# A change to a kernel

A Trainium2 kernel in raw Bass. Each change is traced through the code before it is run; then its result is given, and at the end why.

## The inputs

From the reference program:

~~~python
D_MODEL = 1024
BATCH = 1
SEQ = 512
DEPTH = 1
D_CONV = D_MODEL
CONV_A_WIDTH = 31
D_RNN = 1536
N_RNN_HEADS = 16
RNN_HEAD_DIM = D_RNN // N_RNN_HEADS
CONV_B_WIDTH = 4
LRU_C = 8.0
D_FF = 4 * D_MODEL
EPS = 1e-6
SPLITS = (D_CONV, D_CONV, D_RNN, D_RNN, D_MODEL, D_MODEL)
D_IN = sum(SPLITS)
DEPTH_2 = 2
N_A_LAYERS = DEPTH_2 // 2
N_B_LAYERS = DEPTH_2 - N_A_LAYERS
HGRN_EXPAND = 128
HGRN_HEADS = D_MODEL // HGRN_EXPAND
HGRN_DK = HGRN_EXPAND
HGRN_DV = D_MODEL // HGRN_HEADS
HGRN_CHUNK = 64
MLA_HEADS = 16
MLA_NOPE = 128
MLA_ROPE = 64
MLA_V = 128
MLA_Q_LORA = 256
MLA_KV_LORA = 256
ROPE_THETA = 10000.0
QBLOCK = 128
D_FF_2 = 4 * D_MODEL
_drawn_inputs = setup_inputs
def setup_inputs(seed=0):
    out = dict(first_inputs(seed))
    for name, value in second_inputs(seed + 1).items():
        if name != "x":
            out[name + "_2"] = value
    return out
def setup_inputs(seed=0):
    import zlib
    import numpy as np
    out = dict(_drawn_inputs(seed))
    spreads = {}
    factors = {'g_mix': 4.281,
     'conv_a_b': 2.858,
     'ln_g': 5.279,
     'ln_b': 6.024,
     'b_rg_a': 8.0,
     'b_rg_x': 8.0,
     'g_mlp': 2.754,
     'hgrn_norm_2': 3.411,
     'hgrn_g_norm_2': 4.615,
     'mla_norm_2': 8.0,
     'mla_q_norm_2': 8.0,
     'kv_in_norm_2': 8.0,
     'kv_norm_2': 8.0,
     'final_norm_2': 8.806,
     'mlp_norm_2': 3.877}
    for name, (base, spread) in spreads.items():
        noise = np.random.default_rng([zlib.crc32(name.encode()), seed]).standard_normal(out[name].shape)
        drawn = base * np.exp(spread * noise) if base else spread * noise
        out[name] = __import__('jax').numpy.asarray(drawn.astype(out[name].dtype))
    for name, factor in factors.items():
        out[name] = (out[name] * factor).astype(out[name].dtype)
    return out
~~~

## The kernel

This version passes the check below. Parts that the changes do not touch are left out, as marked.

~~~python
from contextlib import ExitStack
import numpy as np
import concourse.bass as bass
from concourse import mybir
P = 128
T = 512
TB = T // P
D = 1024
KD = D // P
D_RNN = 1536
RT = D_RNN // P
TAPS_A = 31
TAPS_B = 4
HEADS_H = 8
HEADS_M = 16
NOPE, ROPE = 128, 64
LORA = 256
D_FF = 4096
Q_FF = D_FF // 4
SCALE = float(NOPE + ROPE) ** -0.5
LEVELS = (64, 32, 16, 8, 4, 2, 1)
Y_BANKS = (4, 5, 6, 0, 1, 2, 3, 4)
BO_BANKS = (6, 7, 0, 1)
EPS = 1e-6
# ... lines 25 to 27 left out
ALU = mybir.AluOpType
ACT = mybir.ActivationFunctionType
AX = mybir.AxisListType.X
VECTOR_WIDTHS = [
# ... lines 32 to 37 left out
COLUMN = {}
# ... lines 39 to 42 left out
N_COLUMNS = _at
CHUNKS = [("ug", 8), ("xb", 6), ("sb", 4), ("gb", 6), ("sa", 4), ("bandya", 8), ("bo", 8), ("wo", 4),
          ("mlp0", 32), ("hg", 16), ("hwo", 4), ("mlp1", 32), ("kvq", 4), ("att", 8), ("mwo", 8),
          ("mlp2", 32)]
FIRST = {}
# ... lines 48 to 51 left out
N_CHUNKS = _at
MASK_COLUMNS = len(LEVELS) * 64 + P
BAND = [(0, 0), (1, 0), (0, 1), (1, 1), (2, 1), (1, 2), (2, 2)]
def build_program(nc, a, out):
    ctx = ExitStack()
    with ctx:
        top = [nc.sbuf_base + (-nc.sbuf_base) % 32]
        def place(name, shape, dt, at=None):
            size = int(np.prod(shape[1:])) * (1 if dt == U8 else 4)
            where = top[0] if at is None else at
            if at is None:
                top[0] += size + (-size) % 32
            return nc.alloc_sbuf_tensor_at(name, list(shape), dt, offset=where), where
        def sem(name):
            return ctx.enter_context(nc.semaphore(name))
        raw, _ = place("raw", [P, 2, 2048], F32)
        w_hi, _ = place("w_hi", [P, 2, 2048], F32R)
        w_lo, _ = place("w_lo", [P, 2, 2048], F32R)
# ... lines 70 to 75 left out
        X, _ = place("X", [P, KD, T], F32)
        XH, a_xh = place("XH", [P, KD, T], F32R)
        XL, _ = place("XL", [P, KD, T], F32R)
        S = top[0]
        TILE = T * 4
        x_tm, _ = place("x_tm", [P, TB, D], F32, S)
        CO, _ = place("CO", [P, KD, T], F32, S)
        LR, _ = place("LR", [P, 6, T], F32, S)
        MH, _ = place("MH", [P, KD, T], F32R, S)
        V, _ = place("V", [P, RT, T], F32, S + 8 * TILE)
        VGH, _ = place("VGH", [P, RT, T], F32R, S + 8 * TILE)
        G, _ = place("G", [P, RT, T], F32, S + 20 * TILE)
        VGL, _ = place("VGL", [P, RT, T], F32R, S + 20 * TILE)
        XBR_MORE = RT * 4 * 4
        XBR, _ = place("XBR", [P, RT, 4 + T], F32, S + 20 * TILE)
        SBG, _ = place("SBG", [P, KD, T], F32, S + 32 * TILE + XBR_MORE)
        ML, _ = place("ML", [P, KD, T], F32R, S + 32 * TILE + XBR_MORE)
        GA, _ = place("GA", [P, KD, T], F32, S + 40 * TILE + XBR_MORE)
        M, _ = place("M", [P, KD, T], F32, S + 40 * TILE + XBR_MORE)
        PAD = TAPS_A - 1
        UP, _ = place("UP", [P, 2, PAD + T], F32, a_tmp + 2 * TILE)
        VH, _ = place("VH", [P, 3, T], F32R, a_tmp)
        VL, _ = place("VL", [P, 3, T], F32R, a_tmp + 3 * TILE)
        assert a_rst == a_tmp + 4 * TILE
        at_end = S + 48 * TILE + XBR_MORE
        FH, _ = place("FH", [P, KD, T], F32R, S)
        FL, _ = place("FL", [P, KD, T], F32R, S + KD * TILE)
        base = S
        OH, _ = place("OH", [P, KD, T], F32R, base)
        OL, _ = place("OL", [P, KD, T], F32R, base + 8 * TILE)
# ... lines 106 to 120 left out
        AH, _ = place("AH", [P, HEADS_M, T], F32R, a_xh)
        AL, _ = place("AL", [P, HEADS_M, T], F32R, S)
        base = S + 16 * TILE
        KN, _ = place("KN", [P, 4, T], F32, base)
        QN, _ = place("QN", [P, 4, T], F32, base + 4 * TILE)
        VT, _ = place("VT", [P, TB, 512], F32, base + 8 * TILE)
        TRIANGLE = TB * (TB + 1) // 2 * P
        PM, _ = place("PM", [P, 2, TRIANGLE], F32, base + 12 * TILE)
        PT, _ = place("PT", [P, TRIANGLE], F32, base + 17 * TILE)
        QR, _ = place("QR", [P, 4, T], F32, base + 20 * TILE)
        KR, _ = place("KR", [P, T], F32, base + 24 * TILE)
# ... lines 132 to 135 left out
        CKH, _ = place("CKH", [P, 2, T], F32R, base + 28 * TILE)
        CKL, _ = place("CKL", [P, 2, T], F32R, base + 30 * TILE)
        CQH, _ = place("CQH", [P, 2, T], F32R, a_tmp)
        CQL, _ = place("CQL", [P, 2, T], F32R, a_tmp + 2 * TILE)
        CQ, _ = place("CQ", [P, 8, T], F32, S + 8 * TILE)
        CK, _ = place("CK", [P, 8, T], F32, S)
# ... lines 142 to 146 left out
        ps = ctx.enter_context(nc.psum_tensor("ps", [P, 8, T], F32))
# ... lines 148 to 150 left out
        halves = sem("halves")
# ... lines 152 to 158 left out
        S_ = {}
        def s_(name):
            if name not in S_:
                S_[name] = sem(name)
            return S_[name]
# ... lines 164 to 171 left out
        def att(name, value):
            return s_(taken_over[name][0]), value + taken_over[name][1]
# ... lines 174 to 181 left out
        def signals(n, what):
            if kind_of[n] == "norm":
                if what in ("hi", "lo"):
                    return 0 if n == "n_fin1" else KD
                return 1 if what in ("ln", "inv") else KD
            if kind_of[n] == "scaled":
                if what in ("hi", "lo"):
                    return KD
                return 0 if n in ("n_hg", "n_mla") else {"sq": KD, "add": KD - 1, "mean": 1, "ln": 1, "inv": 1}[what]
            if kind_of[n] == "small":
                return 1 if what in ("mean", "ln", "inv") else 2
            return {"mlp": {"t": 4 + 32, "sq": 32, "fh": 32, "fl": 4 + 32, "dn": 4 + 32}, "sum": {"x": 4 + KD}}[kind_of[n]][what]
        def sig(n, what):
            return s_(kind_of[n] + "_" + what)
        def at(n, what, value):
            stages = kinds[kind_of[n]]
            return sig(n, what), value + sum(signals(m, what) for m in stages[:stages.index(n)])
        def half_at(c, j=1):
            return 2 * c + (5 + j)
        def col(name, k=0, n=1):
            return vec[:, COLUMN[name] + k:COLUMN[name] + k + n]
        def dcol(name, k):
            return vec[:, bass.ds(k + COLUMN[name], 1)]
        def w8(t, s, n):
            v = t[:, s].rearrange("p (k n) -> p k n", k=8)
            return [v[:, k, n * P:(n + 1) * P] for k in range(8)]
        def w1(t, s, kt):
            v = t[:, s, 0:kt * P].rearrange("p (k n) -> p k n", k=kt)
            return [v[:, k] for k in range(kt)]
        def rows(b):
            return slice(b * (b + 1) // 2 * P, (b + 1) * (b + 2) // 2 * P)
        def y_half(n):
            return y_tm[:, n % TB, n // TB * 512:n // TB * 512 + 512]
        class Count:
            def __init__(self, eng, name):
                self.eng, self.sem, self.at = eng, s_(name), 0
            def put(self, instruction):
                instruction.then_inc(self.sem, 1)
                self.at = self.at + 1
                return self.at
            def wait(self, value=None):
                self.eng.wait_ge(self.sem, self.at if value is None else value)
        def inverse_act(act, n, width, dst=None):
            act.activation(rst[:, 0], ps[:, 7], ACT.Ln, bias=col("eps"), scale=1.0 / width).then_inc(sig(n, "ln"), 1)
            act.wait_ge(*at(n, "ln", 1))
            act.activation(rst[:, 1] if dst is None else dst, rst[:, 0], ACT.Exp, scale=-0.5)\
                .then_inc(sig(n, "inv"), 1)
        def norm_act(act, n, ready, split=True, first=None):
            for k in range(KD):
                act.wait_ge(*ready(k))
                if k >= 4:
                    act.wait_ge(*at(n, "mean", k - 3))
# ... lines 234 to 242 left out
        def norm_pe(pe, n):
            for k in range(KD):
                pe.wait_ge(*at(n, "sq", k + 1))
                pe.matmul(ps[:, 7], ones[:], tmp[:, k % 4], start=k == 0, stop=k == KD - 1)\
                    .then_inc(sig(n, "mean"), 1)
        def norm_dve(dve, n, gain, off=0, split=True, invert=True):
            if invert:
                dve.wait_ge(*at(n, "inv", 1))
            for k in range(KD + 1):
                if k < KD:
                    if split and k >= 2:
                        dve.wait_ge(*at(n, "lo", k - 1))
                    dve.scalar_tensor_tensor(tmp[:, 2 + k % 2] if split else X[:, k], X[:, k],
                                             col(gain, off + k), rst[:, 1], ALU.mult, ALU.mult)\
                        .then_inc(sig(n, "t"), 1)
                if split and k >= 1:
                    dve.wait_ge(*at(n, "hi", k))
                    dve.tensor_tensor(XL[:, k - 1], tmp[:, 2 + (k - 1) % 2], XH[:, k - 1].bitcast(F32),
                                      ALU.subtract).then_inc(sig(n, "lo"), 1)
        def scaled_act(act, n, k, ready, gain, off=0, xh=XH):
            act.wait_ge(*ready)
            act.activation(xh[:, k], X[:, k], ACT.Copy, scale=col(gain, off + k)).then_inc(sig(n, "hi"), 1)
        def square_act(act, n, k):
            if k >= 4:
                act.wait_ge(*at(n, "add", k - 4 + (k == 4)))
            act.activation(tmp[:, k % 4], X[:, k], ACT.Square).then_inc(sig(n, "sq"), 1)
        def rest_act(act, n):
            act.wait_ge(*at(n, "mean", 1))
            inverse_act(act, n, D)
        def scaled_dve(dve, n, k, gain, off=0, xh=XH, xl=XL):
            dve.wait_ge(*at(n, "hi", k + 1))
            dve.scalar_tensor_tensor(xl[:, k], X[:, k], col(gain, off + k), xh[:, k].bitcast(F32), ALU.mult,
                                     ALU.subtract).then_inc(sig(n, "lo"), 1)
        def square_dve(dve, n, k):
            if k == 0:
                return
            dve.wait_ge(*at(n, "sq", k + 1))
            if k >= 2:
                dve.wait_ge(*at(n, "add", k - 1))
            dve.tensor_tensor(rst[:, 0], rst[:, 0] if k >= 2 else tmp[:, 0], tmp[:, k % 4], ALU.add)\
                .then_inc(sig(n, "add"), 1)
        def squares_pe(pe, n):
            pe.wait_ge(*at(n, "add", KD - 1))
            pe.matmul(ps[:, 7], ones[:], rst[:, 0], start=True, stop=True).then_inc(sig(n, "mean"), 1)
        block = ctx.enter_context(nc.Block())
        @block.sync
        def _(sp):
# ... lines 290 to 295 left out
            def slot_free(c):
                sp.wait_ge(lo_done, c + 1)
            def load8(c, s, w, col0, row0=0, waited=False):
                if not waited:
                    slot_free(c)
                v = raw[:, s].rearrange("p (k n) -> p k n", k=8)
                for h in range(2):
                    sp.dma_start(v[:, 4 * h:4 * h + 4],
                                 w[bass.ds(row0 + 512 * h, 512), bass.ds(col0, 256)]
                                 .rearrange("(k p) n -> p k n", p=P)).then_inc(raw_in[s], 16)
            def load1(c, s, w, col0, kt):
                slot_free(c)
                v = raw[:, s, 0:kt * P].rearrange("p (k n) -> p k n", k=kt)
                for h in range(2):
                    sp.dma_start(v[:, h * kt // 2:(h + 1) * kt // 2],
                                 w[h * kt * P // 2:(h + 1) * kt * P // 2, bass.ds(col0, P)]
                                 .rearrange("(k p) n -> p k n", p=P)).then_inc(raw_in[s], 16)
            w_in = a["w_in"]
            def load_pairs(stage, iters, col0):
                c = FIRST[stage]
                with sp.Fori(0, iters) as i:
                    for s in range(2):
                        load8(2 * i + c + s, s, w_in, i * 512 + 256 * s + col0)
# ... lines 319 to 361 left out
            def load_mlp(c, up, down):
                with sp.Fori(0, 4) as q:
                    with sp.Fori(0, 2) as i:
                        for s in range(2):
                            load8(8 * q + 2 * i + c + s, s, up, q * Q_FF + i * 512 + 256 * s)
                    with sp.Fori(0, 2) as i:
                        for s in range(2):
                            load8(8 * q + 2 * i + c + 4 + s, s, down, i * 512 + 256 * s, q * Q_FF)
# ... lines 370 to 418 left out
            for b, (ready, n) in enumerate((("y_act", 3), ("y_dve", 3), ("y_act", 4), ("y_dve", 4))):
                sp.wait_ge(s_(ready), n)
                sp.dma_start(out[0, b * P:(b + 1) * P], y_tm[:, b]).then_inc(out_done, 16)
            sp.wait_ge(out_done, 16 * TB)
# ... lines 423 to 425 left out
            def split_lo(c, s):
                pool.wait_ge(hi_done, c + 1)
                pool.tensor_tensor(w_lo[:, s], raw[:, s], w_hi[:, s].bitcast(F32), ALU.subtract)\
                    .then_inc(lo_done, 1)
# ... lines 430 to 440 left out
        def _(act):
            def split_hi(c, s):
                act.wait_ge(raw_in[s], 16 * (c - s) + 32)
                act.wait_ge(halves, 2 * c + 2)
                act.activation(w_hi[:, s], raw[:, s], ACT.Copy).then_inc(hi_done, 1)
            for k in range(KD):
                act.wait_ge(s_("x_turned"), k + 1)
# ... lines 448 to 454 left out
            def four_columns(stage, i, dst, func, bias, off=0):
                c = FIRST[stage]
                for j in range(4):
                    act.wait_ge(halves, half_at(2 * i + c + j // 2, j % 2))
                    act.activation(dst[:, bass.ds(4 * i + j, 1), off:off + T], ps[:, j:j + 1], func,
                                   bias=dcol("b_in", 4 * i + bias + j)).then_inc(ev, 1)
                    if j % 2:
                        split_hi(2 * i + c + j // 2 + 2, j // 2)
            def columns(stage, iters, dst, func, bias, off=0):
                with act.Fori(0, iters) as i:
                    four_columns(stage, i, dst, func, bias, off)
# ... lines 466 to 477 left out
            def gelu_act(g):
                for j in range(3):
                    if g:
                        act.wait_ge(s_("gb_g"), 3 * g - 2 + j)
                    act.wait_ge(ev, 4 + 36 + 3 * g + j + 1)
                    act.activation(ps[:, 4 + j], G[:, 3 * g + j], ACT.Square).then_inc(s_("gb_zz"), 1)
                for j in range(3):
                    act.wait_ge(s_("gb_p"), 3 * g + j + 1)
                    act.activation(ps[:, 4 + j], ps[:, 4 + j], ACT.Tanh, scale=0.7978845608028654)\
                        .then_inc(s_("gb_th"), 1)
# ... lines 488 to 557 left out
            def sum_act(st, chunks, n, gain, off=0, xh=XH):
                per = KD // chunks
                for k in range(KD):
                    if k % per == 0:
                        split_hi(FIRST[st] + k // per + 2, k // per % 2)
                    scaled_act(act, n, k, at(st, "x", k + 5), gain, off, xh)
                    square_act(act, n, k)
                rest_act(act, n)
            def mlp_act(n, after):
                c = FIRST[n]
                def up(q):
                    with act.Fori(0, 2) as i:
                        for j in range(4):
                            act.wait_ge(*at(n, "t", 8 * q + 4 * i + j + 5))
                            act.activation(FH[:, bass.ds(4 * i + j, 1)], tmp[:, j % 2:j % 2 + 1], ACT.Square)\
                                .then_inc(sig(n, "fh"), 1)
                            if j % 2:
                                split_hi(8 * q + 2 * i + c + j // 2 + 2, j // 2)
# ... lines 576 to 590 left out
            def after_mlp0(k):
                act.wait_ge(*at("mlp0", "dn", 28 + k + 1))
                act.activation(XH[:, k], X[:, k], ACT.Copy, scale=small[:, 48 + k:49 + k]).then_inc(sig("n_hg", "hi"), 1)
                if k >= 2:
                    act.wait_ge(s_("f_add"), max(2 * k - 4, 2))
                act.activation(tmp[:, k % 2], X[:, k], ACT.Square).then_inc(s_("f_sq"), 1)
                act.activation(tmp[:, 2 + k % 2], X[:, k], ACT.Square, scale=col("g_final", k)).then_inc(s_("f_sq"), 1)
# ... lines 598 to 607 left out
            def gates_act(h, before=True):
                act.wait_ge(s_("h_q0"), h + 1)
                act.activation(HSG[:, 0], HZ[:], ACT.Sigmoid).then_inc(s_("hq_sg"), 1)
                act.wait_ge(s_("h_f0"), h + 1)
                act.activation(HF[:], HF[:], ACT.Sigmoid).then_inc(s_("hf_sg"), 1)
                split_hi(2 * h + c + 2, 0)
            def out_gate_act(h, n):
                act.wait_ge(s_("h_g0"), h + 1)
                act.activation(HSG[:, 1], HGATE[:, n], ACT.Sigmoid).then_inc(s_("hg_sg"), 1)
            def decays_act(h, n):
                act.wait_ge(s_("hf_done"), h + 1)
                act.activation(HF[:], HF[:], ACT.Ln).then_inc(s_("h_ln"), 1)
                act.wait_ge(s_("h_scan"), h + 1)
                act.activation(HEB[:, n], HF[:], ACT.Exp).then_inc(s_("h_eb"), 1)
                act.wait_ge(s_("h_kd_arg"), h + 1)
                act.activation(HKD[:, n], HKD[:, n], ACT.Exp).then_inc(s_("h_kd_e"), 1)
                for l in range(len(LEVELS)):
                    act.wait_ge(s_("h_arg"), 14 * h + 2 * l + 2)
                    act.activation(HE[:, l], HE[:, l], ACT.Exp).then_inc(s_("h_e"), 1)
                split_hi(2 * h + c + 3, 1)
            def values_act(h, n):
                act.wait_ge(s_("h_vt"), h + 1)
                act.activation(HV[:, n].rearrange("p b v -> p (b v)"), ps[:, 3], ACT.Copy).then_inc(s_("h_v"), 1)
# ... lines 631 to 662 left out
            def after_mlp1(k):
                scaled_act(act, "n_mla", k, at("mlp1", "dn", 28 + k + 1), "mla_norm_2")
                square_act(act, "n_kv", k)
# ... lines 666 to 672 left out
            def small_squares(n, W):
                for k in range(2):
                    act.wait_ge(*at(n, "c", k + 1))
                    act.activation(W[:, 4 + k], W[:, k], ACT.Square).then_inc(sig(n, "sq"), 1)
            def small_rest(n, W, hi):
                act.wait_ge(*at(n, "mean", 1))
                inverse_act(act, n, LORA, W[:, 6])
                for k in range(2):
                    act.wait_ge(*at(n, "t", k + 1))
                    act.activation(hi[:, k], W[:, 2 + k], ACT.Copy).then_inc(sig(n, "hi"), 1)
# ... lines 683 to 691 left out
            with act.Fori(0, 4) as i:
# ... lines 693 to 706 left out
                def exps(h):
                    for b in range(TB):
                        act.wait_ge(*att("a_nmax", 16 * i + 4 * h + b + 1))
                        act.wait_ge(*att("a_pt", 16 * i + 4 * h + b + 1))
                        act.activation(PM[:, h % 2, rows(b)], ps[:, b, 0:(b + 1) * P], ACT.Exp,
                                       bias=small[:, 100 + b:101 + b], scale=SCALE,
                                       accum_out=small[:, 104 + b:105 + b]).then_inc(att("a_exp", 0)[0], 1)
                def turned(h):
                    for b in range(TB):
                        act.wait_ge(*att("a_pt", 16 * i + 4 * h + b + 9))
                        act.wait_ge(*att("a_pv", 4 * i + h + 1))
                        act.activation(PT[:, rows(b)], ps[:, 4 + b % 2, 0:(b + 1) * P], ACT.Copy).then_inc(att("a_ptc", 0)[0], 1)
                def out_hi(h):
                    act.wait_ge(*att("a_pv", 4 * i + h + 2))
                    act.activation(AH[:, bass.ds(4 * i + h, 1)], ps[:, 6:7], ACT.Copy).then_inc(att("ah_done", 0)[0], 1)
# ... lines 722 to 728 left out
            def after_mlp2(k):
                act.wait_ge(*at("mlp2", "dn", 28 + k + 1))
                if k >= 4:
                    act.wait_ge(s_("y_add"), max(k - 4, 1))
                act.activation(tmp[:, k % 4], X[:, k], ACT.Square).then_inc(s_("y_sq"), 1)
                act.activation(X[:, k], X[:, k], ACT.Copy, scale=col("final_norm_2", k)).then_inc(s_("y_gain"), 1)
# ... lines 735 to 746 left out
        def _(dve):
# ... lines 748 to 777 left out
            dve.tensor_scalar(e, ch, 2.0, None, ALU.mult).then_inc(s_("ch_done"), 1)
            dve.wait_ge(*at("n_mix", "lo", KD))
            dve.memset(UP[:, :, 0:PAD], 0.0).then_inc(s_("pads"), 1)
            dve.wait_ge(s_("pads"), 2)
# ... lines 782 to 810 left out
            for i in range(3):
                for k in range(TAPS_B):
                    for j in range(4):
# ... lines 814 to 824 left out
                        else:
                            dve.wait_ge(part, 12 * i + 4 * (k - 1) + j + 1)
                            dve.scalar_tensor_tensor(dst, src, w, acc, ALU.mult, ALU.add)\
                                .then_inc(part if k < TAPS_B - 1 else s_("v_done"), 1)
            dve.wait_ge(s_("v_done"), RT)
            conv_a(3)
# ... lines 831 to 865 left out
            def gate_input(i):
                for j in range(3):
                    dve.tensor_scalar(VH[:, j:j + 1], V[:, bass.ds(3 * i + j, 1)], 1.0, None, ALU.mult).then_inc(s_("vh_done"), 1)
                for j in range(3):
                    dve.wait_ge(s_("vh_done"), 3 * i + j + 1)
                    dve.tensor_tensor(VL[:, j:j + 1], V[:, bass.ds(3 * i + j, 1)], VH[:, j:j + 1].bitcast(F32),
                                      ALU.subtract).then_inc(s_("vl_done"), 1)
# ... lines 873 to 876 left out
            for k in range(KD):
                dve.wait_ge(s_("uh_done"), k + 1)
                dve.tensor_tensor(XL[:, k], CO[:, k], XH[:, k].bitcast(F32), ALU.subtract).then_inc(s_("ul_done"), 1)
            def group(i, last=False):
                tiles = [(j, bass.ds(3 * i + j, 1), 3 * i + j + 1) for j in range(3)]
                dve.wait_ge(halves, half_at(2 * i + c))
# ... lines 883 to 934 left out
            def residual(n, c, per, banks_free, m, after):
# ... lines 936 to 938 left out
                for k in range(KD):
                    dve.wait_ge(halves, half_at(c + k // 2, k % 2) if per == 2 else half_at(c + k))
                    dve.tensor_tensor(X[:, k], X[:, k], ps[:, k % 4], ALU.add).then_inc(xs, 1)
                    if k:
# ... lines 943 to 947 left out
            def mlp_dve(n, after):
                c = FIRST[n]
                def up(q):
                    with dve.Fori(0, 2) as i:
                        for j in range(4):
                            f = 8 * q + 4 * i + j
                            t, t2 = tmp[:, j % 2:j % 2 + 1], tmp[:, 2 + j % 2:3 + j % 2]
                            dve.wait_ge(halves, half_at(8 * q + 2 * i + c + j // 2, j % 2))
                            dve.wait_ge(*at(n, "fl", f + 3))
                            dve.scalar_tensor_tensor(t, ps[:, j:j + 1], 0.0, rst[:, 1:2], ALU.max, ALU.mult)\
                                .then_inc(sig(n, "t"), 1)
                            dve.wait_ge(*at(n, "t", f + 5))
                            dve.tensor_tensor(t2, t, t, ALU.mult).then_inc(sig(n, "sq"), 1)
                            dve.wait_ge(*at(n, "sq", f + 1))
                            dve.wait_ge(*at(n, "fh", f + 1))
                            dve.tensor_tensor(FL[:, bass.ds(4 * i + j, 1)], t2, FH[:, bass.ds(4 * i + j, 1)].bitcast(F32),
                                              ALU.subtract).then_inc(sig(n, "fl"), 1)
# ... lines 965 to 977 left out
                after(KD - 1)
            def sum_scaled(st, per, banks_free, n, gain, off=0, xh=XH, xl=XL):
                m = n[2:]
                dve.sem_inc(sig(m, "fl"), 4)
                dve.sem_inc(sig(m, "t"), 4)
                def after(k):
                    scaled_dve(dve, n, k, gain, off, xh, xl)
                    square_dve(dve, n, k)
                residual(st, FIRST[st], per, banks_free, m, after)
                dve.wait_ge(*at(n, "inv", 1))
# ... lines 988 to 992 left out
            def after_mlp0(k):
                dve.wait_ge(*at("n_hg", "hi", k + 1))
                dve.scalar_tensor_tensor(XL[:, k], X[:, k], small[:, 48 + k:49 + k], XH[:, k].bitcast(F32), ALU.mult,
                                         ALU.subtract).then_inc(sig("n_hg", "lo"), 1)
                if k == 0:
                    return
                for n, acc in enumerate((HZ, HF)):
                    dve.wait_ge(s_("f_sq"), 2 * k + n + 1)
                    if k >= 2:
                        dve.wait_ge(s_("f_add"), 2 * (k - 2) + n + 1)
                    dve.tensor_tensor(acc[:], acc[:] if k >= 2 else tmp[:, 2 * n], tmp[:, 2 * n + k % 2], ALU.add)\
                        .then_inc(s_("f_add"), 1)
            dve.wait_ge(s_("f_gain"), 1)
            mlp_dve("mlp0", after_mlp0)
            dve.memset(HP[:], 0.0).then_inc(s_("h_ready"), 1)
            dve.wait_ge(consts_in, 32 + 32)
# ... lines 1009 to 1028 left out
            def gates_dve(h):
                dve.wait_ge(halves, half_at(2 * h + c, 1))
                dve.tensor_tensor(HZ[:], ps[:, 0], HR[:], ALU.mult).then_inc(s_("h_q0"), 1)
                dve.tensor_tensor(HF[:], ps[:, 1], HR[:], ALU.mult).then_inc(s_("h_f0"), 1)
            def levels_dve(h):
                for l in range(len(LEVELS) + 1):
# ... lines 1035 to 1038 left out
                    if l == 0:
                        dve.copy_predicated(HP[:], masks[:, 7 * 256:9 * 256], ps[:, 6]).then_inc(s_("h_g_free"), 1)
                    else:
                        m = LEVELS[l - 1]
                        dve.copy_predicated(
# ... lines 1044 to 1046 left out
            def decays_dve(h, n):
# ... lines 1048 to 1061 left out
                b4 = b.rearrange("p (c t) -> p c t", t=P)
                last = b4[:, :, P - 1:P].to_broadcast([P, TB, P])
                dve.tensor_tensor(HKD[:, n].rearrange("p (c t) -> p c t", t=P), last, b4, ALU.subtract)\
                    .then_inc(s_("h_kd_arg"), 1)
                for l, m in enumerate(LEVELS):
                    bv = b.rearrange("p (g u t) -> p g u t", u=2, t=m)
                    ev = HE[:, l].rearrange("p (g u t) -> p g u t", u=2, t=m)
# ... lines 1069 to 1071 left out
            def rest_dve(h, n):
                dve.wait_ge(halves, half_at(2 * h + c + 1, 1))
                dve.tensor_tensor(HVF[:], ps[:, 3], HR[:], ALU.mult).then_inc(s_("h_vf"), 1)
                dve.tensor_tensor(HGATE[:, n], ps[:, 2], HR[:], ALU.mult).then_inc(s_("h_g0"), 1)
            def decayed_dve(h, n):
# ... lines 1077 to 1080 left out
                dve.tensor_tensor(HKD[:, n], HKD[:, n], HK[:], ALU.mult).then_inc(s_("h_kd"), 1)
                for l, m in enumerate(LEVELS):
                    ev = HE[:, l].rearrange("p (g u t) -> p g u t", u=2, t=m)
                    qv = HQ[:].rearrange("p (g u t) -> p g u t", u=2, t=m)
# ... lines 1085 to 1088 left out
            def head_dve(h, n, more=True):
# ... lines 1090 to 1098 left out
                for b_ in range(3):
                    st = ps[:, 7, b_ * P:(b_ + 1) * P]
                    if b_ == 0:
                        dve.tensor_copy(HS[:, 0], st).then_inc(s_("h_s"), 1)
                    else:
                        dve.wait_ge(s_("h_s"), 3 * h + b_)
                        dve.scalar_tensor_tensor(HS[:, b_], HS[:, b_ - 1], HEB[:, n, b_ * P + P - 1:b_ * P + P], st,
# ... lines 1106 to 1131 left out
            def after_mlp1(k):
                scaled_dve(dve, "n_mla", k, "mla_norm_2")
                square_dve(dve, "n_kv", k)
            mlp_dve("mlp1", after_mlp1)
            for k in range(KD):
                scaled_dve(dve, "n_kv", k, "kv_in_norm_2", 0, XH2, XL2)
            dve.wait_ge(*at("n_kv", "inv", 1))
            c = FIRST["kvq"]
            def small_copy(n, W, bank, ready):
                for k in range(2):
                    dve.wait_ge(halves, ready[k])
                    dve.tensor_tensor(W[:, k], ps[:, bank + k], rst[:, 1], ALU.mult).then_inc(sig(n, "c"), 1)
            def small_norm_dve(n, W, gain, hi, lo):
                dve.wait_ge(*at(n, "inv", 1))
                for k in range(2):
                    dve.scalar_tensor_tensor(W[:, 2 + k], W[:, k], col(gain, k), W[:, 6], ALU.mult, ALU.mult)\
                        .then_inc(sig(n, "t"), 1)
                for k in range(2):
                    dve.wait_ge(*at(n, "hi", k + 1))
                    dve.tensor_tensor(lo[:, k], W[:, 2 + k], hi[:, k].bitcast(F32), ALU.subtract).then_inc(sig(n, "lo"), 1)
            small_copy("cq", CQ, 4, [half_at(c), half_at(c + 1)])
            small_copy("ckv", CK, 0, [half_at(c + 2, 0), half_at(c + 2, 1)])
# ... lines 1154 to 1165 left out
            small_norm_dve("ckv", CK, "kv_norm_2", CKH, CKL)
            dve.wait_ge(*at("ckv", "lo", 2))
            dve.wait_ge(*at("cq", "lo", 2))
            dve.sem_inc(att("al_done", 0)[0], 1)
            with dve.Fori(0, 4) as i:
# ... lines 1171 to 1178 left out
                def row_max(h):
                    for b in range(TB):
                        t = 16 * i + 4 * h + b
                        dg = ps[:, b, b * P:(b + 1) * P]
                        dve.wait_ge(*att("a_qk", t + 1))
                        dve.tensor_tensor(dg, dg, neg_t[:], ALU.add).then_inc(att("a_mask", 0)[0], 1)
                        dve.wait_ge(*att("a_mask", t + 1))
                        dve.tensor_reduce(small[:, 96 + b:97 + b], ps[:, b, 0:(b + 1) * P], AX, ALU.max)\
                            .then_inc(att("a_max", 0)[0], 1)
                        dve.wait_ge(*att("a_max", t + 1))
                        dve.tensor_scalar(small[:, 100 + b:101 + b], small[:, 96 + b:97 + b], -SCALE, None, ALU.mult)\
                            .then_inc(att("a_nmax", 0)[0], 1)
                def scale_rows(h):
                    for b in range(TB):
                        t = 16 * i + 4 * h + b
                        dve.wait_ge(*att("a_exp", t + 5))
                        dve.reciprocal(small[:, 108 + b:109 + b], small[:, 104 + b:105 + b]).then_inc(att("a_rs", 0)[0], 1)
                        dve.wait_ge(*att("a_rs", t + 1))
                        dve.tensor_scalar(PM[:, h % 2, rows(b)], PM[:, h % 2, rows(b)], small[:, 108 + b:109 + b], None,
                                          ALU.mult).then_inc(att("a_pm", 0)[0], 1)
# ... lines 1199 to 1208 left out
            def after_mlp2(k):
                if k == 0:
                    return
                dve.wait_ge(s_("y_sq"), k + 1)
                if k >= 2:
                    dve.wait_ge(s_("y_add"), k - 1)
                dve.tensor_tensor(rst[:, 0], rst[:, 0] if k >= 2 else tmp[:, 0], tmp[:, k % 4], ALU.add)\
                    .then_inc(s_("y_add"), 1)
            mlp_dve("mlp2", after_mlp2)
            dve.wait_ge(s_("y_inv"), 2)
            for n in range(1, 2 * TB, 2):
# ... lines 1220 to 1223 left out
        def _(pe):
            pe.sem_inc(halves, 4)
            pe.wait_ge(ident_in, 16)
            for k in range(KD):
# ... lines 1228 to 1232 left out
                mm.then_inc(s_("x_turned"), 1)
            def product(dst, his, los, xh, xl, start=True, stop=True):
                n = len(his)
                for k in range(n):
                    pe.matmul(dst, his[k], xh[k], start=start and k == 0, stop=False)
                    pe.matmul(dst, his[k], xl[k], start=False, stop=False)
                    mm = pe.matmul(dst, los[k], xh[k], start=False, stop=stop and k == n - 1)
                return mm
            def product_x(dst, his, los, xh, xl, start=True, stop=True):
                n = len(his)
                for k in range(n):
                    pe.matmul(dst, xh[k], his[k], start=start and k == 0, stop=False)
                    pe.matmul(dst, xh[k], los[k], start=False, stop=False)
                    mm = pe.matmul(dst, xl[k], his[k], start=False, stop=stop and k == n - 1)
                return mm
            def tiles(t, n=KD, first=0):
                return [t[:, first + k] for k in range(n)]
            def chunk_in(c):
                pe.wait_ge(lo_done, c + 3)
            def half8(s, n, bank, xh, xl):
                product(ps[:, bank], w8(w_hi, s, n), w8(w_lo, s, n), tiles(xh), tiles(xl)).then_inc(halves, 1)
            def pair(s, bank, xh, xl, ready=None):
                h = [w8(w_hi, s, n) for n in range(2)]
                l = [w8(w_lo, s, n) for n in range(2)]
                for k in range(KD):
                    if ready is not None:
                        pe.wait_ge(*ready(k))
                    for n in range(2):
                        dst = ps[:, bank + n]
                        pe.matmul(dst, h[n][k], xh[:, k], start=k == 0, stop=False)
                        pe.matmul(dst, h[n][k], xl[:, k], start=False, stop=False)
                        mm = pe.matmul(dst, l[n][k], xh[:, k], start=False, stop=k == KD - 1)
                        if k == KD - 1:
                            mm.then_inc(halves, 1)
            pe.wait_ge(consts_in, 32)
            norm_pe(pe, "n_mix")
            def plain(c, iters, ev, xh, xl, ready=None):
                with pe.Fori(0, iters) as i:
                    for j in range(2):
                        chunk_in(2 * i + c + j)
                        pe.wait_ge(*ev(4 * i + 2 * j + 2))
                        if j == 0 and ready is not None:
                            pair(0, 0, xh, xl, ready)
                        else:
                            half8(j, 0, 2 * j, xh, xl)
                            half8(j, 1, 2 * j + 1, xh, xl)
            def z_bank(first):
                return lambda v: (s_("z_evac"), v + first)
            plain(FIRST["ug"], 4, z_bank(0), XH, XL, lambda k: at("n_mix", "lo", k + 1))
            plain(FIRST["xb"], 3, z_bank(16), XH, XL)
            plain(FIRST["sb"], 2, z_bank(28), XH, XL)
# ... lines 1284 to 1289 left out
            for i in range(2):
                for j in range(2):
                    chunk_in(2 * i + c + j)
                    pe.wait_ge(s_("z_evac"), 48 + 4 * i + 2 * j + 2)
                    half8(j, 0, 2 * j, XH, XL)
                    half8(j, 1, 2 * j + 1, XH, XL)
                if i == 0:
                    pe.wait_ge(s_("xc_add"), KD - 1)
                    pe.matmul(ps[:, 7], ones[:], rst[:, 0], start=True, stop=True).then_inc(s_("var_mm"), 1)
            c = FIRST["bandya"]
            pe.wait_ge(s_("ln_inv"), 1)
            pe.wait_ge(s_("z_evac"), 4 + 56)
            pe.wait_ge(s_("gb_g"), RT)
            def band_ya(i, banks_free=None):
                chunk_in(2 * i + c)
                pe.wait_ge(s_("vl_done"), 3 * i + 3)
                if banks_free is not None:
                    pe.wait_ge(*banks_free)
                for gate in range(2):
                    for o in range(3):
                        ks = [n for n, (r, q) in enumerate(BAND) if q == o]
                        wt = [[t[:, 0, (7 * gate + n) * P:(7 * gate + n + 1) * P] for n in ks] for t in (w_hi, w_lo)]
                        mm = product(ps[:, 3 * gate + o], wt[0], wt[1],
                                     [VH[:, BAND[n][0]] for n in ks], [VL[:, BAND[n][0]] for n in ks])
                    mm.then_inc(halves, 1)
                chunk_in(2 * i + c + 1)
                pe.wait_ge(s_("ma_done"), 2 * i + 2)
                pair(1, 6, XH, XL, lambda k: (s_("ul_done"), k + 1))
            band_ya(0)
            with pe.Fori(1, 4) as i:
                band_ya(i, (s_("lru_r"), 3 * i))
            def single(c, kt, ev, xh, xl, banks=(0, 1, 2, 3), ready=None):
                with pe.Fori(0, 2) as i:
                    for j in range(4):
                        chunk_in(4 * i + c + j)
                        pe.wait_ge(*ev(4 * i + j + 1))
                        h, l = w1(w_hi, j % 2, kt), w1(w_lo, j % 2, kt)
                        for k in range(kt):
                            if ready is not None and j == 0:
                                pe.wait_ge(*ready(k))
                            mm = product(ps[:, banks[j]], [h[k]], [l[k]], [xh[:, k]], [xl[:, k]],
                                         start=k == 0, stop=k == kt - 1)
                            if k in (kt // 2 - 1, kt - 1):
                                mm.then_inc(halves, 1)
            pe.wait_ge(s_("ma_done"), 2 + KD)
            single(FIRST["bo"], RT, lambda v: (s_("yb_evac"), v), VGH, VGL, BO_BANKS, lambda k: (s_("vg_lo"), k + 1))
            plain(FIRST["wo"], 2, lambda v: at("wo", "x", v), MH, ML, lambda k: (s_("ml_done"), k + 1))
            def mlp_pe(n, xh, xl):
                c = FIRST[n]
                def up(q, i, first=False):
                    for j in range(2):
                        chunk_in(8 * q + 2 * i + c + j)
                        pe.wait_ge(*at(n, "dn", 8 * q + 2 * j + 2))
                        pe.wait_ge(*at(n, "t", 8 * q + 4 * i + 2 * j + 2))
                        if first and j == 0:
                            pair(0, 0, xh, xl, lambda k: at("n_" + n, "lo", k + 1))
                            squares_pe(pe, "n_" + n)
                        else:
                            half8(j, 0, 2 * j, xh, xl)
                            half8(j, 1, 2 * j + 1, xh, xl)
                def down(q):
                    with pe.Fori(0, 2) as i:
                        for j in range(2):
                            chunk_in(8 * q + 2 * i + c + 4 + j)
                            if j:
                                pe.wait_ge(*at(n, "t", 8 * q + 12))
                            pe.wait_ge(*at(n, "dn", 8 * q + 4 * i + 2 * j + 2))
                            if j == 0:
                                pe.wait_ge(*at(n, "t", 8 * q + 10))
                                pair(0, 0, FH, FL, lambda k: at(n, "fl", 8 * q + 5 + k))
                            else:
                                half8(1, 0, 2, FH, FL)
                                half8(1, 1, 3, FH, FL)
                up(0, 0, first=True)
                up(0, 1)
                down(0)
                with pe.Fori(1, 4) as q:
                    with pe.Fori(0, 2) as i:
                        up(q, i)
                    down(q)
            mlp_pe("mlp0", XH, XL)
            c = FIRST["hg"]
            def gates_pe(h):
                chunk_in(2 * h + c)
                pair(0, 0, XH, XL, lambda k: at("n_hg", "lo", k + 1))
            def rest_pe(h):
                chunk_in(2 * h + c + 1)
                pair(1, 2, XH, XL)
            def turn_values(h):
                pe.wait_ge(s_("h_vf"), h + 1)
                for b in range(TB):
                    mm = pe.transpose(ps[:, 3, b * P:(b + 1) * P], HVF[:, b * P:(b + 1) * P], ident[:])
                mm.then_inc(s_("h_vt"), 1)
            def head_pe(h, n, more=True):
                if more:
                    pe.wait_ge(s_("h_q0"), h + 1)
                    pe.wait_ge(s_("h_f0"), h + 1)
                    gates_pe(h + 1)
                pe.wait_ge(s_("h_t1"), h + 1)
                pe.wait_ge(s_("h_qk"), 14 * h + 14)
                for b in range(TB):
                    t = slice(b * P, (b + 1) * P)
                    mm = pe.matmul(ps[:, 6, t], HK[:, t], HQ[:, t], start=True, stop=True)
                mm.then_inc(s_("h_g"), 1)
                for l, m in enumerate(LEVELS):
                    if l >= 2:
                        pe.wait_ge(s_("h_g_free"), 8 * h + l)
# ... lines 1397 to 1418 left out
                for b in range(TB):
                    t = slice(b * P, (b + 1) * P)
                    mm = pe.matmul(ps[:, 6, t], HV[:, n, b], HP[:, t], start=True, stop=b == 0)
                    if b:
# ... lines 1423 to 1427 left out
                pe.matmul(ps[:, 7], ones[:], tmp[:, 0], start=True, stop=True).then_inc(s_("h_mean"), 1)
            pe.wait_ge(*at("mlp0", "dn", 34))
            gates_pe(0)
            pe.wait_ge(s_("f_add"), 2 * (KD - 1))
            pe.matmul(ps[:, 7], ones[:], HZ[:], start=True, stop=True).then_inc(s_("f_sums"), 1)
            pe.matmul(ps[:, 6], ones[:], HF[:], start=True, stop=True).then_inc(s_("f_mm"), 2)
            pe.wait_ge(*at("mlp0", "dn", 36))
            rest_pe(0)
            turn_values(0)
# ... lines 1437 to 1440 left out
            head_pe(7, 1, more=False)
            plain(FIRST["hwo"], 2, lambda v: at("hwo", "x", v), OH, OL, lambda k: (s_("ho_done"), k + 1))
            mlp_pe("mlp1", XH, XL)
            c = FIRST["kvq"]
            def one_tile(c, s, bank, xh, xl, ready=None):
                chunk_in(c)
                h, l = w1(w_hi, s, 8), w1(w_lo, s, 8)
                for k in range(KD):
                    if ready is not None:
                        pe.wait_ge(*ready(k))
                    mm = product(ps[:, bank], [h[k]], [l[k]], [xh[:, k]], [xl[:, k]], start=k == 0, stop=k == KD - 1)
                    if k in (KD // 2 - 1, KD - 1):
                        mm.then_inc(halves, 1)
            def small_norm_pe(n, W):
                for k in range(2):
                    pe.wait_ge(*at(n, "sq", k + 1))
                    mm = pe.matmul(ps[:, 7], ones[:], W[:, 4 + k], start=k == 0, stop=k == 1)
                mm.then_inc(sig(n, "mean"), 1)
            one_tile(c, 0, 4, XH, XL, lambda k: at("n_mla", "lo", k + 1))
            one_tile(c + 1, 1, 5, XH, XL)
            squares_pe(pe, "n_kv")
            chunk_in(c + 2)
            pe.wait_ge(*at("mlp1", "dn", 36))
            pair(0, 0, XH2, XL2, lambda k: at("n_kv", "lo", k + 1))
            small_norm_pe("cq", CQ)
            one_tile(c + 3, 1, 2, XH2, XL2)
# ... lines 1467 to 1471 left out
            c = FIRST["att"]
            pe.wait_ge(*at("cq", "lo", 2))
            pe.sem_inc(att("a_pt", 0)[0], 8)
            pe.sem_inc(att("a_pv", 0)[0], 1)
            with pe.Fori(0, 4) as i:
                def part(t, s, at, k, step, n):
                    return [t[:, s, at + q * step:at + q * step + n] for q in range(k)]
                chunk_in(2 * i + c)
                pe.wait_ge(*att("a_exp", 16 * i + 4))
                for h in range(4):
                    mm = product(ps[:, h], part(w_hi, 0, h * P, 2, 512, P), part(w_lo, 0, h * P, 2, 512, P),
                                 tiles(CQH, 2), tiles(CQL, 2))
                mm.then_inc(halves, 1)
                for h in range(2):
                    mm = product(ps[:, 4 + h], part(w_hi, 0, 1024 + h * P, 2, 256, P),
                                 part(w_lo, 0, 1024 + h * P, 2, 256, P), tiles(CQH, 2), tiles(CQL, 2))
                mm.then_inc(halves, 1)
                chunk_in(2 * i + c + 1)
                for h in range(4):
                    if h == 0:
                        pe.wait_ge(*at("ckv", "lo", 2))
                    pe.wait_ge(*att("qn_done", 4 * i + h + 1))
                    mm = product(ps[:, h], part(w_hi, 1, h * P, 2, 512, P), part(w_lo, 1, h * P, 2, 512, P),
                                 tiles(CKH, 2), tiles(CKL, 2))
                    if h == 0:
# ... lines 1497 to 1502 left out
                for b in range(TB):
                    if b == 2:
                        pe.wait_ge(*att("qr_done", 2 * i + 2))
                    mm = product_x(ps[:, 4 + b], part(w_hi, 1, 1024, 2, 512, 512), part(w_lo, 1, 1024, 2, 512, 512),
                                   [CKH[:, k, b * P:(b + 1) * P] for k in range(2)],
                                   [CKL[:, k, b * P:(b + 1) * P] for k in range(2)])
                mm.then_inc(halves, 1)
                def scores(h):
                    r = slice(ROPE * (h % 2), ROPE * (h % 2) + ROPE)
                    for b in range(TB):
                        n = (b + 1) * P
                        pe.wait_ge(*att("a_exp", 16 * i + 4 * h + b + 1))
                        pe.matmul(ps[:, b, 0:n], QN[:, h, b * P:n], KN[:, h, 0:n], start=True, stop=False)
                        pe.matmul(ps[:, b, 0:n], QR[r, h // 2, b * P:n], KR[r, 0:n], start=False, stop=True)\
                            .then_inc(att("a_qk", 0)[0], 1)
                def turn(h):
                    for b in range(TB):
                        t = 16 * i + 4 * h + b
                        pe.wait_ge(*att("a_pm", t + 1))
                        pe.wait_ge(*att("a_ptc", t + 1))
                        for j in range(b + 1):
                            mm = pe.transpose(ps[:, 4 + b % 2, j * P:(j + 1) * P],
                                              PM[:, h % 2, rows(b)][:, j * P:(j + 1) * P], ident[:])
                        mm.then_inc(att("a_pt", 0)[0], 1)
                def weigh(h):
                    pe.wait_ge(*att("al_done", 4 * i + h + 1))
                    for b in range(TB):
                        pe.wait_ge(*att("a_ptc", 16 * i + 4 * h + b + 3))
                        for j in range(b + 1):
                            mm = pe.matmul(ps[:, 6, b * P:(b + 1) * P], VT[:, j, h * P:(h + 1) * P],
                                           PT[:, rows(b)][:, j * P:(j + 1) * P], start=j == 0, stop=j == b)
                    mm.then_inc(att("a_pv", 0)[0], 1)
# ... lines 1535 to 1537 left out
                for h in range(4):
                    if h < 3:
                        scores(h + 1)
                    turn(h)
                    weigh(h)
            pe.wait_ge(*att("al_done", 1 + HEADS_M))
            single(FIRST["mwo"], 16, lambda v: at("mwo", "x", v), AH, AL)
            mlp_pe("mlp2", XH2, XL2)
            def turn_back(n):
                if Y_BANKS[n] < 4:
                    pe.wait_ge(*at("mlp2", "dn", 33 + Y_BANKS[n]))
                for j in range(4):
                    k = 4 * (n // TB) + j
                    pe.wait_ge(s_("y_gain"), k + 1)
                    mm = pe.transpose(ps[:, Y_BANKS[n], j * P:(j + 1) * P], X[:, k, n % TB * P:(n % TB + 1) * P], ident[:])
                mm.then_inc(s_("y_turned"), 1)
# ... lines 1554 to 1563 left out
def level_masks():
    s, t = np.arange(P)[:, None], np.arange(P)[None, :]
    out = [((s // (2 * m) == t // (2 * m)) & (s % (2 * m) < m))[:, np.arange(P) % (2 * m) >= m] for m in LEVELS]
    return np.ascontiguousarray(np.concatenate(out + [s == t], axis=1).astype(np.float32))
def rotary():
    half = ROPE // 2
    inv_freq = np.float32(10000.0) ** (-np.arange(half, dtype=np.float32) / np.float32(half))
    ang = (np.arange(T, dtype=np.float32)[:, None] * inv_freq[None, :]).T
    cos, sin = np.cos(ang), np.sin(ang)
    swap = np.zeros((P, P), np.float32)
    swap[np.arange(P), np.arange(P) ^ half] = 1.0
    return np.concatenate([cos] * 4), np.concatenate([-sin, sin] * 2), swap
def constants():
    cos, sin, swap = rotary()
    r = np.ones((P, T), np.float32)
    r[:, ::P] = 0.0
    return {
        "ident": np.eye(P, dtype=np.float32), "ones": np.ones((P, P), np.float32),
        "level_masks": level_masks(), "reset": r, "cos": cos, "sin": sin, "swap": swap,
        "neg": np.triu(np.full((P, P), -1e30, np.float32), 1),
    }
def pack_vectors(inputs):
    cols = []
    for name, n in VECTOR_WIDTHS:
        if name == "eps":
            v = np.full((P, 1), EPS, np.float32)
        elif name in ("conv_a_w", "conv_b_w"):
            w = np.asarray(inputs[name])[0]
            v = w.reshape(w.shape[0], -1, P).transpose(2, 1, 0).reshape(P, n)
        else:
            v = np.asarray(inputs[name]).reshape(n, P).T
        cols.append(v)
    return np.ascontiguousarray(np.concatenate(cols, axis=1))
WEIGHTS = ["w_in", "w_a_out", "w_rg_a", "w_rg_x", "w_b_out", "w_o", "w_1", "w_2", "hgrn_w_q_2", "hgrn_w_f_2",
           "hgrn_w_i_2", "hgrn_w_g_2", "hgrn_w_o_2", "mla_w_dq_2", "mla_w_uq_2", "mla_w_o_2"]
PLAIN = ["x", "kv_w_dkv_2", "kv_w_uk_2", "kv_w_uv_2", "mlp_w_up_2", "mlp_w_down_2"]
def kernel(**inputs):
# ... lines 1601 to 1607 left out
    for name, v in arrays.items():
        sent[f"in_{name}"] = v
        ap = nc.dram_tensor(f"in_{name}", v.shape, mybir.dt.from_np(v.dtype), kind="ExternalInput").ap()
        aps[name] = ap[0] if name in WEIGHTS else ap
    out = nc.dram_tensor("out_0", (1, T, D), F32, kind="ExternalOutput").ap()
    build_program(nc, aps, out)
# ... lines 1614 to 1616 left out
~~~

## The check

Each version is built for the chip and then run in the instruction-level simulator with its race detector on. The run must end, and the outputs must be finite and agree with the reference within bounds. A version can fail by a data race, a semaphore race, a deadlock, NaN or inf, wrong values, a read of memory that it has not written, or a refusal by the build. The simulator fills memory that was never written with NaN and refuses most reads of bytes that still belong to an earlier tile.

## Change 1, to the kernel above

~~~diff
--- before.py
+++ after.py
@@ -1334,6 +1334,21 @@
             pe.wait_ge(s_("ma_done"), 2 + KD)
             single(FIRST["bo"], RT, lambda v: (s_("yb_evac"), v), VGH, VGL, BO_BANKS, lambda k: (s_("vg_lo"), k + 1))
             plain(FIRST["wo"], 2, lambda v: at("wo", "x", v), MH, ML, lambda k: (s_("ml_done"), k + 1))
+            def pair_rows(s, bank, xh, xl, ready=None):
+                h = [w8(w_hi, s, n) for n in range(2)]
+                l = [w8(w_lo, s, n) for n in range(2)]
+                for k in range(KD):
+                    if ready is not None:
+                        pe.wait_ge(*ready(k))
+                    for w, x in ((h, xh), (h, xl), (l, xh)):
+                        for turn in range(2):
+                            for n in range(2):
+                                r = slice(64 * (n ^ turn), 64 * (n ^ turn) + 64)
+                                last = w is l and k == KD - 1 and turn == 1
+                                mm = pe.matmul(ps[:, bank + n], w[n][k][r], x[r, k], start=k == 0 and w is h and x is xh
+                                               and turn == 0, stop=last)
+                                if last:
+                                    mm.then_inc(halves, 1)
             def mlp_pe(n, xh, xl):
                 c = FIRST[n]
                 def up(q, i, first=False):
@@ -1342,11 +1357,10 @@
                         pe.wait_ge(*at(n, "dn", 8 * q + 2 * j + 2))
                         pe.wait_ge(*at(n, "t", 8 * q + 4 * i + 2 * j + 2))
                         if first and j == 0:
-                            pair(0, 0, xh, xl, lambda k: at("n_" + n, "lo", k + 1))
+                            pair_rows(0, 0, xh, xl, lambda k: at("n_" + n, "lo", k + 1))
                             squares_pe(pe, "n_" + n)
                         else:
-                            half8(j, 0, 2 * j, xh, xl)
-                            half8(j, 1, 2 * j + 1, xh, xl)
+                            pair_rows(j, 2 * j, xh, xl)
                 def down(q):
                     with pe.Fori(0, 2) as i:
                         for j in range(2):
~~~

### Trace

1. The diff by hunk.
 - Hunk 1 adds `pair_rows(s, bank, xh, xl, ready)`. It reads `w_hi[:, s]`, `w_lo[:, s]`, `xh` and `xl` in 64-partition slices, writes PSUM banks `bank` and `bank + 1`, and increments `halves`.
 - Hunk 2, in `up`, replaces `pair(0, 0, ...)` for the first chunk, and the two `half8` calls otherwise, by `pair_rows`. Banks are 0,1 for j=0 and 2,3 for j=1. It serves mlp0, mlp1 and mlp2. `down` is untouched.

2. Are the new operands well formed? `w8` gives `v[:, k, n * P:(n + 1) * P]`, a [128, 128] view. `w[n][k][r]` cuts it to [64, 128], starting at partition 0 or 64. `x[r, k]` is [64, 512] at the same partitions. The output is `ps[:, bank + n]`, [128, 512] fp32, which is exactly one 2 KiB bank. The Trainium skill (TensorE: Matmul & The Clock Gate) takes the row tile from the operands' start partition and allows 0/32/64/96. Both operands are F32R as before, and both have the same contraction length of 64. The operands close as legal.

3. Does the arithmetic cover every product once? For k=0, (h, xh):
 - turn 0: n=0 has `n ^ turn` = 0, rows 0-63 into bank 0; n=1 has 1, rows 64-127 into bank 1.
 - turn 1: n=0 has 1, rows 64-127 into bank 0; n=1 has 0, rows 0-63 into bank 1.
 Each bank gets both row halves. The same holds for (h, xl) and (l, xh), and for k=4 and k=7. That is 6 matmuls per k and bank, 48 per bank, in place of 24 of full height. The sum is the same apart from fp32 order.

4. Are `start` and `stop` placed well? `start` needs k=0, `w is h`, `x is xh` and turn 0. It is true for n=0 on bank 0 and n=1 on bank 1, the first write to each bank. (h, xl) fails `x is xh`, and (l, xh) fails `w is h`. A start clears only its own bank, so bank 1's start leaves bank 0's bits alone. `last` needs `w is l`, k=7, turn 1, which is the final matmul of each bank. This closes.

5. Are the `halves` counts kept? `mm.then_inc(halves, 1)` fires for n=0 and n=1 at k=7, turn 1, making 2 per chunk. The old `pair` gave 2 and two `half8` calls gave 2. For q=0, i=0, j=0, DVE waits at `half_at(c, 0)` = 2c+5 for bank 0 and `half_at(c, 1)` = 2c+6 for bank 1. With the initial 4, the first increment gives 2c+5 after bank 0's 48th matmul, the second gives 2c+6 after bank 1's. The remaining PE work at 2c+5 is the final write to bank 1, so the DVE read of bank 0 meets no pending write there. `split_hi` waits for `halves >= 2 * c + 2` and so still sees both banks finished before its slot is overwritten. No added wait can deadlock.

6. Are the banks free at entry? The waits `at(n, "dn", 8 * q + 2 * j + 2)` and `at(n, "t", 8 * q + 4 * i + 2 * j + 2)` stand before the branch and cover both banks of chunk j. At q=0, i=1, j=1 the second is 8, with the preset of 4, so four up columns have been evacuated, banks 2 and 3 among them. At q=3, i=1, j=1 it is 32. The deletion removes no wait.

7. Is the input ready? The first call waits for `at("n_" + n, "lo", k + 1)` before each k, as `pair` did, before either row half is read. Later calls in `up` follow the first one in PE order, after all eight values were seen. `chunk_in` still precedes each call. The weight and activation bytes have the same writers as before.

8. What does splitting into rows do to writes of one bank? The issue sequence within one product is (rows 0-63, bank 0), (64-127, bank 1), (64-127, bank 0), (0-63, bank 1). Call these A, B, C, D. A and C use disjoint row tiles of one tiling mode and write the same addresses of bank 0; B and D do the same on bank 1. The sequence repeats as A', B', C', D', and C and A' are again disjoint tiles on bank 0. The Trainium skill (PSUM — Partial Sum Buffer) says that different row tiles cannot access one PSUM bank at the same time, that the ISA does not prevent it, and that software must synchronise them. It reports errors or wrong sums from such a pair.

9. Does the `n ^ turn` order provide the separation? B shares its row tile with C, so C cannot stream until B's rows are free. TensorE matmuls start and end in program order by the skill's traces, so A should end no later than B, and C should come after A. Likewise D follows C's start, which follows B. At the repeat, A' shares rows with D, and C ends before D. On physical timing the alternation appears to keep same-bank writes apart.

10. Is that an established order for a race check? Step 9 gives a timing argument. No semaphore wait stands between A and C: the only `wait_ge` in the function is on `ready(k)`, about the XL producer, and later calls have none at all. Through shared row tiles alone, B precedes C, but nothing ties A to B, because they are on separate row tiles and meant to overlap. A and C are then two writes to bank 0, all four quadrants, with no dependency chain between them. In-order completion supplies the order only if the checker credits it across row tiles. The question stays open and is the chief risk.

11. Does older code already establish this? In `scores` a 128-row matmul precedes each 64-row one on `ps[:, b]`. Those row sets overlap, and a full-height matmul always separates odd from even heads. No printed passing code writes a bank from disjoint row tiles without a full-height matmul and PE's wait on `a_exp` between them, so it gives no cover.

12. What about the boundaries? After the first `pair_rows`, `squares_pe` writes bank 7 with all 128 rows. A second `pair_rows` begins with rows 0-63 on a different bank, sharing its tile with the preceding D. `down` then uses full-height matmuls. The boundaries raise no new unordered same-bank pair of disjoint tiles, since re-entry to a bank follows the waits on `t` and `dn`.

13. Weighing. Values, counts, bank reuse and operands close in steps 2 to 7. The remaining fault candidate is the accumulation from rows 0-63 and 64-127 into one bank without a synchronising wait, first met in mlp0's first chunk at k=0. The alternation reads as a serious defence and may suffice. Under a detector that demands explicit order across row tiles, it does not. The forecast leans narrowly to a PSUM conflict report, with a pass nearly as likely.

Verdict before the run: it fails with a data race (chance of passing: 47 in 100).

### Result

The version failed with a data race.

~~~text
PsumBankConflict: PSUM bank conflict (core 0): PE WRITE(ps) and the earlier PE WRITE(ps) both use PSUM bank 0, partitions 0-31, and nothing orders them: the earlier instruction is PE instruction #2234 and engine PE is only synchronized with PE instructions through #2185. PSUM collision: two Tensor Engine matmuls from different row tiles (stationary operands at SBUF partitions 0 and 64, tiling mode 64x128) write the same PSUM bank quadrant (partitions 0-127 and 0-127) without ordering. The PE array runs different row tiles of one tiling mode concurrently; on trn2 this is NRT error 1004 (PSUM_COLLISION) at 4 or more fp32 columns per matmul and silently wrong sums at 1-2 columns.
Prior Instruction I-8472 :  PE Matmult wait:S[scaled_lo]>=1 out=[dt.float32@ps_set:[[4096, 128], [1, 512]]] in=[dt.float32r@XH_59_set:[[4096, 64], [1, 512]], dt.float32r@w_hi_50_set:[[4096, 64], [1, 128]]] start_tensor_calc=True stop_tensor_calc=False tile_size=(64, 128) tile_position=(0, 0) 
Current Instruction I-8474 :  PE Matmult out=[dt.float32@ps_set:[[4096, 128], [1, 512]]] in=[dt.float32r@XH_59_set+262144:[[4096, 64], [1, 512]], dt.float32r@w_hi_50_set+262144:[[4096, 64], [1, 128]]] start_tensor_calc=False stop_tensor_calc=False tile_size=(64, 128) tile_position=(64, 0) 
~~~

## Trying a fix

Step 10 found it: prior I-8472 (tile position (0, 0)) is its A, current I-8474 ((64, 0)) its C, both on bank 0. A repair must make `pe` wait between row tiles; moving `turn` outermost needs just one such wait per chunk.

~~~diff
--- before.py
+++ after.py
@@ -191,5 +191,6 @@
             if kind_of[n] == "small":
                 return 1 if what in ("mean", "ln", "inv") else 2
-            return {"mlp": {"t": 4 + 32, "sq": 32, "fh": 32, "fl": 4 + 32, "dn": 4 + 32}, "sum": {"x": 4 + KD}}[kind_of[n]][what]
+            return {"mlp": {"t": 4 + 32, "sq": 32, "fh": 32, "fl": 4 + 32, "dn": 4 + 32, "rows": 32},
+                    "sum": {"x": 4 + KD}}[kind_of[n]][what]
         def sig(n, what):
             return s_(kind_of[n] + "_" + what)
@@ -1335,19 +1336,21 @@
             single(FIRST["bo"], RT, lambda v: (s_("yb_evac"), v), VGH, VGL, BO_BANKS, lambda k: (s_("vg_lo"), k + 1))
             plain(FIRST["wo"], 2, lambda v: at("wo", "x", v), MH, ML, lambda k: (s_("ml_done"), k + 1))
-            def pair_rows(s, bank, xh, xl, ready=None):
+            def pair_rows(s, bank, xh, xl, turned, ready=None):
                 h = [w8(w_hi, s, n) for n in range(2)]
                 l = [w8(w_lo, s, n) for n in range(2)]
-                for k in range(KD):
-                    if ready is not None:
-                        pe.wait_ge(*ready(k))
-                    for w, x in ((h, xh), (h, xl), (l, xh)):
-                        for turn in range(2):
+                for turn in range(2):
+                    if turn:
+                        pe.wait_ge(*turned)
+                    for k in range(KD):
+                        if ready is not None and turn == 0:
+                            pe.wait_ge(*ready(k))
+                        for w, x in ((h, xh), (h, xl), (l, xh)):
                             for n in range(2):
                                 r = slice(64 * (n ^ turn), 64 * (n ^ turn) + 64)
-                                last = w is l and k == KD - 1 and turn == 1
+                                last = w is l and k == KD - 1
                                 mm = pe.matmul(ps[:, bank + n], w[n][k][r], x[r, k], start=k == 0 and w is h and x is xh
-                                               and turn == 0, stop=last)
+                                               and turn == 0, stop=last and turn == 1)
                                 if last:
-                                    mm.then_inc(halves, 1)
+                                    mm.then_inc(halves if turn else turned[0], 1)
             def mlp_pe(n, xh, xl):
                 c = FIRST[n]
@@ -1357,9 +1360,10 @@
                         pe.wait_ge(*at(n, "dn", 8 * q + 2 * j + 2))
                         pe.wait_ge(*at(n, "t", 8 * q + 4 * i + 2 * j + 2))
+                        turned = at(n, "rows", 8 * q + 4 * i + 2 * j + 2)
                         if first and j == 0:
-                            pair_rows(0, 0, xh, xl, lambda k: at("n_" + n, "lo", k + 1))
+                            pair_rows(0, 0, xh, xl, turned, lambda k: at("n_" + n, "lo", k + 1))
                             squares_pe(pe, "n_" + n)
                         else:
-                            pair_rows(j, 2 * j, xh, xl)
+                            pair_rows(j, 2 * j, xh, xl, turned)
                 def down(q):
                     with pe.Fori(0, 2) as i:
~~~

Within a turn each bank receives one row tile; the wait on both closing matmuls separates the turns. Sixteen calls per MLP give 32 increments, matching `rows`, and `halves` still rises twice per chunk. Re-entry to a bank follows the existing waits on `t` and `dn`. The main risk is the one added semaphore, since names are already shared and taken over; a second is the change between 64-row and full-height writes. A pass is likely. Chance of passing: 77 in 100.

The patched version passed the check.

The run confirms that the patched version passes, though it was not run on a chip. The patch cures the fault: within a turn each bank takes one row tile, and the wait on `rows` orders the turns. The row split stays, with both row tiles still free to overlap inside a turn. What it gives up is overlap across the turn boundary, once per call of `pair_rows`. A wait is not the only possible repair, as the try's "must" suggests: row tiles that write separate banks need none between them, but their sums must then be added afterwards. No other printed place needs mending.

## Why change 1 failed

The rule comes from the Trainium skill (PSUM — Partial Sum Buffer): different row tiles may not write one bank and quadrant at once, and software must order them. The skill measured error 1004 at four or more fp32 columns; here there are 512, so a chip is exposed too, although no chip run of this interleaving is shown.

Before the change, `pair` and `half8` used full-height matmuls, so no two row tiles met and queue order was enough.

The trace in hindsight. Step 8 found the pair on bank 0 with its rule, and step 10 named the fact that decides it, though it left the question open: "No semaphore wait stands between A and C". Step 9 rests on a guess: "C cannot stream until B's rows are free" and the alternation that "appears to keep same-bank writes apart". The skill gives start and end order, yet lets one matmul's drain overlap the next one's fill, and it asks software to synchronise row tiles. The result settles the doubt of step 10: for two writes to one bank quadrant from different row tiles of one tiling mode, the checker credits neither program order nor a row tile shared with a matmul between them as ordering. The counts of steps 3, 5 and 6 hold, and the patched version keeps the two increments of `halves` per chunk.

To carry over. When matmuls from different row tiles write one quadrant of a PSUM bank, list the writes there in order by row tile. Between writes from different row tiles of one tiling mode, look for an explicit drain or a wait that can pass only after the earlier matmul has completed, whether on a PE matmul's increment or through another engine that waited for it. Alternating banks supplies none.
